# A change to a kernel

A Trainium2 kernel in Tile. Each change is traced through the code before it is run; then its result is given, and at the end why.

## The inputs

From the reference program:

~~~python
D_MODEL = 1024
BATCH = 1
SEQ = 2048
DEPTH = 1
MEM_LEN = 256
RMS_EPS = 1e-6
RW_HEADS = 8
RW_HEAD_DIM = 64
RW_WIDTH = RW_HEADS * RW_HEAD_DIM
DECAY_LORA = 64
AAA_LORA = 64
LNX_EPS = 64e-5
L2_EPS = 1e-12
SW_HEADS = 8
SW_KV_HEADS = 2
SW_GROUP = SW_HEADS // SW_KV_HEADS
SW_HEAD_DIM = 64
SW_WIDTH = SW_HEADS * SW_HEAD_DIM
SW_KV_WIDTH = SW_KV_HEADS * SW_HEAD_DIM
WINDOW = 128
BLOCK = 128
ROPE_THETA = 10000.0
NEG_INF = -1e30
X_HEADS = 4
X_HEAD_DIM = 128
X_WIDTH = X_HEADS * X_HEAD_DIM
N_BRANCHES = 3
IN_SPLITS = (RW_WIDTH, RW_WIDTH, RW_WIDTH, DECAY_LORA, AAA_LORA, RW_WIDTH,
             SW_WIDTH, SW_KV_WIDTH, SW_KV_WIDTH, SW_WIDTH,
             X_WIDTH, X_WIDTH,
             N_BRANCHES * D_MODEL)
IN_WIDTH = sum(IN_SPLITS)
kernel_name = 'hybrid_rwkv7_swa_sink_memxattn_gated'
~~~

The reference program's inputs, by name, type and shape:

~~~text
x: float32 [1, 2048, 1024]
mem: float32 [1, 256, 1024]
positions: int32 [1, 2048]
norm_g: float32 [1, 1024]
mem_norm_g: float32 [1, 1024]
w_in: float32 [1, 1024, 7552]
mu_rkv: float32 [1, 3, 512]
mu_wa: float32 [1, 2, 64]
w0: float32 [1, 512]
w2: float32 [1, 64, 512]
a0: float32 [1, 512]
a2: float32 [1, 64, 512]
k_k: float32 [1, 512]
k_a: float32 [1, 512]
r_k: float32 [1, 8, 64]
lnx_g: float32 [1, 512]
lnx_b: float32 [1, 512]
q_norm_g: float32 [1, 64]
k_norm_g: float32 [1, 64]
sinks: float32 [1, 8]
xq_norm_g: float32 [1, 128]
xk_norm_g: float32 [1, 128]
w_mem_kv: float32 [1, 1024, 1024]
w_proj_a: float32 [1, 512, 1024]
w_proj_b: float32 [1, 512, 1024]
w_proj_c: float32 [1, 512, 1024]
w_out: float32 [1, 1024, 1024]
~~~

## The kernel

This version passes the check below. Parts that the changes do not touch are left out, as marked.

~~~python
import math
from contextlib import ExitStack
import numpy as np
import concourse.bass as bass
import concourse.tile as tile
from concourse import mybir
F32 = mybir.dt.float32
F32R = mybir.dt.float32r
BF16 = mybir.dt.bfloat16
I32 = mybir.dt.int32
AF = mybir.ActivationFunctionType
ALU = mybir.AluOpType
AX = mybir.AxisListType
PSUM = bass.MemoryType.PSUM
T, D, M = 2048, 1024, 256
# ... lines 16 to 21 stand in the diff
DEC = 0.5 * math.exp(-0.5)
B_R, B_K, B_V, B_WA, B_ZA, B_Q, B_SK, B_SV, B_ZB, B_XQ, B_ZC, B_G = 0, 4, 8, 12, 13, 17, 21, 22, 23, 27, 31, 35
PV = {}
_n = 0
for _name, _w in (("norm_g", 8), ("mem_norm_g", 8), ("mu_r", 4), ("mu_k", 4), ("mu_v", 4), ("mu_wa", 1),
                  ("w0", 4), ("a0", 4), ("k_k", 4), ("k_a", 4), ("r_k", 4), ("lnx_g", 4), ("lnx_b", 4),
                  ("q_g", 1), ("k_g", 1), ("xq_g", 1), ("xk_g", 1)):
    PV[_name] = (_n, _w)
    _n += _w
NPV = _n
LAT = {"PE": 200, "DVE": 45, "ACT": 35, "POOL": 80, "SP": 30}
NAMES = {mybir.EngineType.PE: "PE", mybir.EngineType.DVE: "DVE", mybir.EngineType.Activation: "ACT",
         mybir.EngineType.Pool: "POOL", mybir.EngineType.SP: "SP"}
class Step:
    def __init__(self, ins, masks):
        self.ins, self.eng = ins, NAMES[ins.engine]
# ... lines 38 to 44 stand in the diff
        return isinstance(self.ins, mybir.InstDMA)
    @staticmethod
    def region(ap, masks):
        t, dims = ap.tensor, tuple(tuple(d) for d in ap.ap)
        if not hasattr(t, "source_name"):
            return None
        if t._space != bass.MemoryType.SB:
            return t.name, 1, 1, dims, t._space == PSUM, ap.dtype
        row = math.prod(list(t.shape)[1:])
        key = dims, ap.offset, row
        if key not in masks:
            p, f = divmod(ap.offset, row)
            m = 1 << f
            for st, n in reversed(dims[1:]):
                if st:
                    m = sum(m << st * i for i in range(n)) if st * n < 4096 else -1
            masks[key] = sum(1 << q for q in range(p // 32, (p + dims[0][1] - 1) // 32 + 1)), m
        return (t.name, *masks[key], dims, False, ap.dtype)
    def n(self, r):
        return math.prod(d[1] for d in r[3][1:])
    def cost_PE(self):
        out, mov, w = self.writes[0], *self.reads[:2]
        n = self.n(out)
# ... lines 68 to 89 stand in the diff
        two = len(self.reads) > 1
        self.dur = (1300 if n > 256 else 900 if n > 64 else 450 + 150 * n) if two else 180 + 0.8 * n
        self.busy = self.dur + 80
    def cost_SP(self):
        self.dur, self.busy = 2200, 420
def steps(instructions, manual, ahead=1000):
    out, masks, seen, byname, opener = [], {}, {}, {}, {}
    for ins in instructions:
        if isinstance(ins, mybir.BassTilePoolBoundary):
            continue
        s = Step(ins, masks)
        for rs, w in ((s.reads, False), (s.writes, True)):
            for name, parts, words, _, psum, _ in rs:
                s.before |= {q for q, w2, p2, m2 in seen.get(name, ()) if (w or w2 or psum) and q is not s and p2 & parts and m2 & words}
        for name, parts, words, *_ in s.reads:
            seen.setdefault(name, []).append((s, False, parts, words))
        for name, parts, words, *_ in s.writes:
            old = seen.setdefault(name, [])
            old[:] = [x for x in old if x[0] is s or x[2] & ~parts or x[3] & ~words] + [(s, True, parts, words)]
        s.before |= {byname[x] for x in manual.get(ins.name, ())}
        s.before |= {opener.setdefault(r[0], s) for r in s.writes + s.reads} - {s}
        for b in s.before:
            b.after.append(s)
        byname[ins.name] = s
        s.rank = len(out)
        if any(r[0].startswith("whl") and (s.bytes or r[5] == F32R) for r in s.writes):
            s.rank = max(s.rank - ahead, min(s.rank, 15))
        if s.eng != "PE" and any(r[4] for r in s.reads):
            s.rank -= 600
        if s.eng == "DVE" and s.writes and s.writes[0][0].startswith(("ibc", "Yi")):
            s.rank += 500
        out.append(s)
    return out
class Tag:
    def __init__(self, bufs):
        self.free, self.queue = [None] * bufs, []
def lay_out(tc, todo):
    metas = {tag: meta.bufs for p in tc.info.pools if p.space != bass.MemoryType.DRAM for tag, meta in p.tag_meta.items()}
    source = {t.name: t.source_name for t in tc.info.tiles}
# ... lines 129 to 134 stand in the diff
            if source[r[0]] in tags and r[0] not in opened:
                opened.add(r[0])
                s.opens.append(r[0])
                tags[source[r[0]]].queue.append(r[0])
    left = {name: len(u) for name, u in users.items()}
    heads = {tag: 0 for tag in tags}
    clock = {e: 0.0 for e in NAMES.values()}
    ready, parked = {e: {} for e in clock}, set()
    orders = {e: [] for e in clock}
    missing = {s: len(s.before) for s in todo}
    def seen_by(s, b):
        if b.eng == s.eng:
# ... lines 147 to 153 stand in the diff
                return None
# ... lines 155 to 160 stand in the diff
        if at is None:
            parked.add(s)
            ready[s.eng].pop(s, None)
        else:
            parked.discard(s)
            ready[s.eng][s] = max([at] + [seen_by(s, b) for b in s.before])
    last = {name: {} for name in users}
    for s in todo:
        if not missing[s]:
            offer(s)
    tile, fp32, wires = (128, 128), False, 0
    for _ in todo:
        best = None
        for e, rs in ready.items():
            if rs:
                at = max(clock[e], min(rs.values()))
                if best is None or at < best[0]:
                    best = at, e
        at, e = best
# ... lines 180 to 186 stand in the diff
            if s.dense and fp32:
                clock[e] += 95
            elif s.tile != tile and s.tile[1] < 128:
                clock[e] += 49
            tile, fp32 = s.tile, not s.dense
        else:
            clock[e] = at + s.busy
        s.end = at + s.dur
        if s.bytes:
            wires = s.end = max(wires, s.end) + s.bytes / 330
        del ready[e][s]
        orders[e].append(s)
        again = set()
        for name in s.opens:
# ... lines 201 to 203 left out
            again.add(tag)
        for name in {r[0] for r in s.reads + s.writes}:
            if e not in last[name] or last[name][e].end < s.end:
                last[name][e] = s
            left[name] -= 1
            if not left[name] and source[name] in tags:
                tags[source[name]].free.append(name)
                again.add(source[name])
        for a in s.after:
            missing[a] -= 1
            if not missing[a]:
                offer(a)
        if again:
# ... lines 217 to 224 stand in the diff
            tc.add_manual_dep(b.ins, a.ins.name, how, reason="order")
def build(tc, A, nsb=4):
    nc = tc.nc
    es = ExitStack()
    V, S, G, PE = nc.vector, nc.scalar, nc.gpsimd, nc.tensor
    def pool(name, bufs, **kw):
# ... lines 231 to 237 stand in the diff
    gp_ = pool("gp", NG)
    bp = pool("bp", 1)
    cp = pool("cp", 1)
    xp = pool("xp", 1)
    def g2(dt=F32, shape=(128, TB)):
        return gp_.tile(list(shape), dt, name="g2")
    ps = pool("ps", 1, space=PSUM)
    def mm_ps():
        return ps.tile([128, 512], F32, name="mm", bufs=2)
    def rw_ps():
        return ps.tile([128, 512], F32, name="rw", bufs=2)
    def s_ps():
        return ps.tile([128, 512], F32, name="as_", bufs=2)
    def o_ps():
        return ps.tile([128, 512], F32, name="oo", bufs=1)
    manual = {}
    def behind(later, earlier, done=False):
        manual.setdefault(later.ins.name, []).append(earlier.ins.name)
        tc.add_manual_dep(later.ins, earlier.ins.name, mybir.DependencyInfo(
            mybir.DependencyClass.Sync if done else mybir.DependencyClass.NoSync, mybir.DependencyReason.DATA), reason="order")
    def const(name, shape, src=None):
        t = (bp if name == "ident" else fp if name == "eye32" else cp).tile(shape, F32, name="c_" + name)
        nc.sync.dma_start(t, A[name] if src is None else src)
# ... lines 261 to 266 left out
    ident = const("ident", [128, 128])
# ... lines 268 to 274 left out
                xt = g2() if h else rp.tile([128, TB], F32, name="rt", bufs=NRT)
# ... lines 276 to 278 left out
    bones = const("bones", [128, 2])
# ... lines 280 to 283 left out
    def pcol(name, i=0):
        o, w = PV[name]
        return pv[:, o + i:o + i + 1]
# ... lines 287 to 295 left out
    def dcol(name, i=0):
        return dv[:, DV[name][0] + i:DV[name][0] + i + 1]
# ... lines 298 to 309 left out
    def rpow(out, in_, add, scale=1.0):
# ... lines 311 to 316 left out
    dp = pool("dp", 1, space=bass.MemoryType.DRAM)
    kept = {}
    def wblock(src, key=None):
        w = wp.tile([128, 2, 512], F32R, name="whl")
        if key in kept:
            nc.sync.dma_start(w.bitcast(F32), kept[key])
            return w[:, 0], w[:, 1]
        raw = wp.tile([128, 512], F32, name="whl")
        nc.sync.dma_start(raw, src)
        S.activation(w[:, 0], raw, AF.Copy)
        V.tensor_tensor(w[:, 1], raw, w[:, 0].bitcast(F32), op=ALU.subtract)
        if key is not None and nsb > 1:
            kept[key] = dp.tile([128, 2, 512], F32, name=f"k{len(kept)}")
            nc.sync.dma_start(kept[key], w.bitcast(F32))
        return w[:, 0], w[:, 1]
    def wtiles(src, k, key=None):
        for b in range(2):
            hi, lo = (t.rearrange("p (k c) -> p k c", k=k // 2) for t in wblock(src[:, b * 512:(b + 1) * 512], key and key + (b,)))
# ... lines 335 to 342 left out
    def norm_T(src_rows, ntile, g, hi, lo, ahead=None):
# ... lines 344 to 352 left out
        for h in range(0, ntile, 2):
            xs = ahead[h // 2] if ahead else load(h)
            for i, xt in zip((h, h + 1), xs):
                for u in range(2):
                    sq = rp.tile([128, 512], BF16, name="ibc", bufs=2)
                    if ahead and u:
                        V.tensor_tensor_reduce(sq, xt[u], xt[u], 1.0, 0.0, ALU.mult, ALU.add, ss[:, i, u:u + 1])
                    else:
                        S.activation(sq, xt[u], AF.Square, accum_out=ss[:, i, u:u + 1])
            V.tensor_tensor(rs[:, h:h + 2], ss[:, h:h + 2, 0], ss[:, h:h + 2, 1], op=ALU.add)
            rpow(rs[:, h:h + 2], rs[:, h:h + 2], EPS, 1.0 / D)
            for i, xt in zip((h, h + 1), xs):
                for u in range(2):
                    V.tensor_scalar(xt[u], xt[u], rs[:, i:i + 1], None, op0=ALU.mult)
            for k in range(0, 8, 2):
                pt = (s_ps if ahead and k % 4 else rw_ps)().rearrange("p (k t) -> p k t", k=2)
                for kk in range(2):
                    for i, xt in enumerate(xs):
                        PE.transpose(pt[:, kk, i * 128:(i + 1) * 128], xt[k // 4][:, (k + kk) % 4 * 128:(k + kk) % 4 * 128 + 128], ident)
                for kk in range(2):
                    o = slice(h * 128, (h + 2) * 128)
                    a, b = (t[(k + kk) // 2][:, (k + kk) % 2, o] if isinstance(t, list) else t[:, k + kk, o] for t in (hi, lo))
                    S.activation(a, pt[:, kk, :256], AF.Copy, scale=g[:, k + kk:k + kk + 1])
                    V.scalar_tensor_tensor(b, pt[:, kk, :256], g[:, k + kk:k + kk + 1], a.bitcast(F32), op0=ALU.mult, op1=ALU.subtract)
    def proj(blk, hT, n=TB):
        o = mm_ps()
        gemm3(o[:, :n], [(w, (hT[0][:, k, :n], hT[1][:, k, :n])) for k, w in enumerate(wtiles(A["w_in"][blk], 8, ("in", blk)))])
        return o
    def tok_stat(sq, nh, ntile, out):
# ... lines 382 to 387 stand in the diff
        w = 128 // nh
        rep = tmp()[:, :ntile * 128]
        V.tensor_copy(rep.rearrange("p (a b) -> p a b", b=w), st[:, :ntile * nh].unsqueeze(2).to_broadcast([128, ntile * nh, w]))
        for i in range(ntile):
            PE.transpose(out[:, i * 128:(i + 1) * 128], rep[:, i * 128:(i + 1) * 128], ident)
    cosT = bp.tile([128, TB], F32, name="cosT")
    sinT = bp.tile([128, TB], F32, name="sinT")
    def rope_tables(b):
        TWO_PI = 2 * math.pi
        parts, rest = [], TWO_PI
        for _ in range(3):
            m, e = math.frexp(rest)
            q = math.ldexp(math.floor(m * 512), e - 9)
            parts.append(q)
            rest -= q
        parts.append(float(np.float32(rest)))
        if True:
            o = slice(b * TB, (b + 1) * TB)
            pi = g2(I32)
            nc.sync.dma_start(pi, A["positions"][:, o].to_broadcast([128, TB]))
            an = g2()
            V.tensor_copy(an, pi)
            V.tensor_scalar(an, an, ropec[:, 0:1], None, op0=ALU.mult)
            ni = g2(I32)
# ... lines 412 to 414 left out
            for c in parts:
                V.scalar_tensor_tensor(an, nf, -c, an, op0=ALU.mult, op1=ALU.add)
            nj = g2(I32)
            V.tensor_scalar(nj, an, 1.0 / TWO_PI, None, op0=ALU.mult)
            V.tensor_copy(nf, nj)
            for c in parts:
                V.scalar_tensor_tensor(an, nf, -c, an, op0=ALU.mult, op1=ALU.add)
            V.tensor_scalar(an, an, math.pi, -math.pi, op0=ALU.min, op1=ALU.max)
            S.activation(nf, an, AF.Sin)
            V.tensor_scalar(sinT, nf, ropec[:, 1:2], None, op0=ALU.mult)
            S.activation(nf, an, AF.Sin, scale=0.5)
            V.tensor_tensor(nf, nf, nf, op=ALU.mult)
            V.tensor_scalar(cosT, nf, -2.0, 1.0, op0=ALU.mult, op1=ALU.add)
    HALVES = [(i + 16) % 32 for i in range(32)]
    def rope(out, u):
        sh = g2()
        V.stream_shuffle(sh, u, HALVES)
        V.tensor_tensor(u, u, cosT, op=ALU.mult)
        V.tensor_tensor(sh, sh, sinT, op=ALU.mult)
        V.tensor_tensor(out, u, sh, op=ALU.add)
    Kd = [dp.tile([128, 2, M], F32, name=f"mk{h}") for h in range(4)]
    Vd = dp.tile([128, 2, 512], F32, name="mv")
    def hT_tiles():
        return (hp.tile([128, 8, TB], F32R, name="hH"), hp.tile([128, 8, TB], F32R, name="hL"))
    def mem_norm():
# ... lines 440 to 445 stand in the diff
            o = mm_ps()[:, :M]
            gemm3(o, [(w, (mT[0][k], mT[1][k])) for k, w in enumerate(wtiles(A["w_mk"][h], 8))])
            sq = g2()[:, :M]
            S.activation(sq, o, AF.Square)
            kg = g2()[:, :M]
            S.activation(kg, o, AF.Copy, scale=dcol("xg"))
            kgs[h] = sq, kg
        def stats(h):
            st = s_ps()
            tok_stat(kgs[h][0], 1, 2, st)
            rs = xp.tile([128, 8], F32, name="st8", bufs=2)
# ... lines 457 to 459 left out
        def scaled(h):
# ... lines 461 to 464 left out
            km = rp.tile([128, 2, M], F32R, name="km", bufs=2)
            S.activation(km[:, 0], kg, AF.Copy)
            V.tensor_tensor(km[:, 1], kg, km[:, 0].bitcast(F32), op=ALU.subtract)
            nc.sync.dma_start(Kd[h], km.bitcast(F32))
        o = [o_ps(), s_ps()]
        for h in range(6):
# ... lines 471 to 480 left out
            for k in range(4 * h - 16, 4 * h - 12):
                wh, wl = wblock(A["w_mv"][k])
# ... lines 483 to 493 left out
    G.memset(carry[0], 0.0)
    Sst = bp.tile([128, 4, 64], F32, name="Sst")
    G.memset(Sst, 0.0)
    Pt = cp.tile([128, NC_, 65], F32, name="Pt")
    G.memset(Pt, 1.0)
    def chunks(t):
        return t.rearrange("p (c t) -> p c t", t=C)
    def shift(o, blk, mu, omu, sb, tag, bufs=1):
        t = rp.tile([128, TB], F32, name=tag, bufs=bufs)
        S.activation(t, o, AF.Copy, scale=omu)
        V.scalar_tensor_tensor(t[:, 1:], o[:, :TB - 1], mu, t[:, 1:], op0=ALU.mult, op1=ALU.add)
        V.scalar_tensor_tensor(t[:, 0:1], carry[sb % 2][:, blk:blk + 1], mu, t[:, 0:1], op0=ALU.mult, op1=ALU.add)
        V.tensor_copy(carry[1 - sb % 2][:, blk:blk + 1], o[:, TB - 1:TB])
        return t
    def tmp(tag="rt", bufs=NRT):
        return rp.tile([128, TB], F32, name=tag, bufs=bufs)
    EV, OD = slice(0, 64), slice(64, 128)
    pend = []
    def rwkv_prep(p, i, Z, sb, hT, lwla, group):
        def big(name):
            if not i:
                return rp.tile([128, NC_, 128], F32, name=name)
            t = wp.tile([128, NC_, 128], F32, name="whl")
            G.memset(t[:, 0, 0:1], 0.0)
# ... lines 518 to 532 stand in the diff
        S.activation(ta, pa, AF.Tanh, scale=0.5, bias=dcol("ha0", p))
        V.tensor_scalar(th, th, 1.0, None, op0=ALU.add)
        cum = tmp()
        V.tensor_tensor_scan(cum, smask, th, 0.0, ALU.mult, ALU.add)
        S.activation(Pt[:, :, 1:], chunks(cum), AF.Exp, scale=-DEC)
        Pl = xp.tile([128, NC_], F32, name="Pl", bufs=4)
        S.activation(Pl, Pt[:, :, C], AF.Copy)
        iP = tmp()
        S.activation(iP, cum, AF.Exp, scale=DEC)
        while pend:
# ... lines 543 to 545 left out
        S.activation(sq, k, AF.Square, scale=pcol("k_k", p))
        st = rw_ps()
        tok_stat(sq, 2, 4, st)
        rs = xp.tile([128, 8], F32, name="st8", bufs=2)
        V.tensor_scalar(rs, st[:, :8], 1e-24, None, op0=ALU.max)
        V.reciprocal(rs, rs)
        rs2 = rw_ps()
        bcast_T(rs2, rs, 2, 4)
        kkh = tmp()
        V.tensor_scalar(kkh, k, dcol("hk_k", p), None, op0=ALU.mult)
        t1 = tmp()
        V.tensor_tensor(chunks(t1), chunks(kkh), Pt[:, :, :C], op=ALU.mult)
        for Q, h in ((QE, EV), (QO, OD)):
            V.scalar_tensor_tensor(Q[h, :, :C], chunks(t1)[h], -2.0, chunks(rs2)[h], op0=ALU.mult, op1=ALU.mult)
        t2 = tmp()
        V.scalar_tensor_tensor(t2, ta, 1.0, kkh, op0=ALU.add, op1=ALU.mult)
        for s, h in ((0, EV), (1, OD)):
            V.tensor_tensor(bk[h, :, s], chunks(t2)[h], chunks(iP)[h], op=ALU.mult)
        f = tmp()
        S.activation(f, ta, AF.Identity, scale=dcol("hk_a", p), bias=dcol("ohk_a", p))
        V.tensor_tensor(k, k, f, op=ALU.mult)
        for s, h in ((1, EV), (0, OD)):
            V.tensor_tensor(bk[h, :, s], chunks(k)[h], chunks(iP)[h], op=ALU.mult)
        rpj = proj(B_R + p, hT)
# ... lines 570 to 577 stand in the diff
            for c in range(4):
                for (Q, h, oh), g in zip(two, gs):
                    PE.matmul(g[:, c], BK[h, c0 + c], Q[h, c0 + c], start=True, stop=True)
            for (Q, h, oh), g in zip(two, gs):
                V.tensor_tensor(AB[h, c0:c0 + 4], g[h], gmask[h].unsqueeze(1).to_broadcast([64, 4, 128]), op=ALU.mult)
                V.tensor_tensor(Q[oh, c0:c0 + 4], g[oh], gmask[oh].unsqueeze(1).to_broadcast([64, 4, 128]), op=ALU.mult)
        Nc = rp.tile([128, NC_, 32], F32, name="Nc")
        for q in range(4):
            qs = slice(32 * q, 32 * q + 32)
            S.activation(Nc[qs], AB[qs, :, 32 * (q % 2):32 * (q % 2) + 32], AF.Copy)
        yield 6.862
        Y = rp.tile([128, NC_, 32], F32, name="Yi")
        V.tensor_copy(Y, eye32.unsqueeze(1).to_broadcast([128, NC_, 32]))
        for s in range(31):
            n = 31 - s
            bc = rp.tile([128, NC_, 32], F32, name="ibc", bufs=2)
            V.stream_shuffle(bc[:, :, :n], Nc[:, :, s + 1:], [s] * 32)
            V.tensor_tensor(bc[:, :, :n], bc[:, :, :n], Y[:, :, s:s + 1].to_broadcast([128, NC_, n]), op=ALU.mult)
            V.tensor_tensor(Y[:, :, s + 1:], Y[:, :, s + 1:], bc[:, :, :n], op=ALU.add)
        yield 18.909
        X = rp.tile([128, NC_, 32], F32, name="ibc", bufs=2)
        V.transpose(X.rearrange("p a b -> p (a b)"), Y.rearrange("p a b -> p (a b)"))
        for q in range(4):
            qs = slice(32 * q, 32 * q + 32)
# ... lines 602 to 613 stand in the diff
        halves = [(slice(b, b + 32), slice(b + 32, b + 64)) for b in (0, 64)]
        for c in range(NC_):
            for u, l in halves:
# ... lines 617 to 628 stand in the diff
        Zc = Z[:, i].rearrange("p e (c o) v -> p e c o v", o=2)
        for o, h in enumerate((EV, OD)):
            S.activation(Zc[OD, 0, :, o], pv_[h, :, 0], AF.Copy)
            S.activation(Zc[EV, 1, :, o], pv_[h, :, 1], AF.Copy)
        for c in range(NC_):
            for u, l in halves:
                PE.matmul(po[u, c], R[l, c], Y[l, c], start=True, stop=True)
        for u, l in halves:
            S.activation(AB[u, :, 32:64], po[u, :NC_], AF.Copy)
# ... lines 638 to 644 stand in the diff
        HH = [(i, e, h, g) for i, g in enumerate(group) for e, h in ((0, EV), (1, OD))]
        ycs = []
        def burst(ms, prev=None, after=()):
            for m in ms:
                for u in after:
                    behind(m, u, True)
                if prev:
                    behind(m, prev)
                after, prev = (), m
            return prev
        def yslot(i, c, e):
            return yps[OD if (c + e) % 2 else EV, i, c % per // 2, e]
        def from_u(c):
            return [PE.matmul(yslot(i, c, e), g[2][h, c, C:], Z[h, i, e, c], start=False, stop=i == n - 1 and c % per == per - 1) for i, e, h, g in HH]
        upds = []
        for c in range(NC_):
            if c % per == 0:
                yps = ps.tile([128, n, per // 2, 2, C], F32, name="yps", bufs=1)
            pw = rw_ps()[:, :n * C].rearrange("p (i t) -> p i t", i=n)
            prev = burst([PE.matmul(pw[h, i], g[1][e][:, c, :C], Z[:, i, e, c], start=True, stop=True) for i, e, h, g in HH], None, upds)
            burst([PE.matmul(yslot(i, c, e), g[1][e][:, c, C:], Z[:, i, e, c], start=i == 0 and c % per == 0, stop=False) for i, e, h, g in HH], prev)
            W = rp.tile([128, n, C], F32, name="W", bufs=1)
            V.tensor_copy(W, pw)
            SP = rp.tile([128, n, C], F32, name="SP", bufs=1)
            for i, e, h, g in HH:
                S.activation(SP[h, i], Z[h, i, e, c], AF.Copy, scale=g[4][h, c:c + 1])
            pu = rw_ps()[:, :n * C].rearrange("p (i t) -> p i t", i=n)
            prev = burst([PE.matmul(pu[h, i], g[2][h, c, :C], W[h, i], start=True, stop=True) for i, e, h, g in HH])
            if c % per:
                prev = burst(from_u(c - 1), prev)
# ... lines 675 to 681 stand in the diff
            if c % per == per - 1:
                burst(from_u(c), prev, upds[:1])
                mean = xp.tile([128, 8], F32, name="st8", bufs=2)
                V.tensor_reduce(mean, yps.rearrange("p i t e v -> p (i t e) v"), axis=AX.X, op=ALU.add)
                V.tensor_scalar(mean, mean, 1.0 / C, None, op0=ALU.mult)
                for i in range(n):
                    if c < per:
                        ycs.append(tmp())
                    V.tensor_tensor(chunks(ycs[i])[:, c // per * per:(c // per + 1) * per], yps[:, i].rearrange("p t e v -> p (t e) v"),
                                    mean[:, i * per:(i + 1) * per].unsqueeze(2).to_broadcast([128, per, C]), op=ALU.subtract)
        for (p, _, _, _, _, yt), yc in zip(group, ycs):
            ysq = tmp()
            S.activation(ysq, yc, AF.Square)
            var = xp.tile([128, 8], F32, name="var", bufs=2)
            V.tensor_reduce(var, chunks(ysq), axis=AX.X, op=ALU.add)
            rpow(var, var, 64e-5, 1.0 / C)
            z = silu2(B_ZA + p, hT)
            def rest(p=p, yt=yt, yc=yc, var=var, z=z):
                V.tensor_tensor(chunks(yc), chunks(yc), var.unsqueeze(2).to_broadcast([128, NC_, C]), op=ALU.mult)
                pt = rw_ps()
                for i in range(4):
                    PE.transpose(pt[:, i * 128:(i + 1) * 128], yc[:, i * 128:(i + 1) * 128], ident)
                yn = tmp()
                S.activation(yn[EV], pt[EV], AF.Identity, scale=dcol("hlnx_g", p)[EV], bias=dcol("hlnx_b", p)[EV])
                yo, po_ = (t.rearrange("p (i a t) -> p i a t", a=2, t=C) for t in (yn[OD], pt[OD]))
# ... lines 707 to 716 left out
        S.activation(t, o, AF.Tanh, scale=0.5)
        V.scalar_tensor_tensor(t, t, 1.0, o, op0=ALU.add, op1=ALU.mult)
# ... lines 719 to 723 left out
        V.tensor_tensor(b, y, a.bitcast(F32), op=ALU.subtract)
        yh.append(a)
        yl.append(b)
    def cross_head(h, sb, hT, yh, yl):
# ... lines 728 to 734 left out
        V.tensor_tensor(ql, o, qh.bitcast(F32), op=ALU.subtract)
# ... lines 736 to 745 left out
        for t2 in range(2):
            sp = s_ps().rearrange("p (a m) -> p a m", a=2)
            for i in range(2):
                tk = slice((2 * t2 + i) * 128, (2 * t2 + i + 1) * 128)
# ... lines 750 to 779 left out
        V.tensor_tensor(z, oo, z, op=ALU.mult)
# ... lines 781 to 795 left out
        S.activation(kg, kp, AF.Copy, scale=pcol("k_g"))
# ... lines 797 to 804 left out
        V.tensor_tensor(kg, kg, bc, op=ALU.mult)
# ... lines 806 to 824 left out
        S.activation(qg, qp, AF.Copy, scale=pcol("q_g"))
# ... lines 826 to 866 left out
        V.tensor_scalar(dn, dn, 2.0, None, op0=ALU.mult)
# ... lines 868 to 886 left out
        V.tensor_tensor(z, ops_, z, op=ALU.mult)
# ... lines 888 to 892 left out
        S.activation(t, gp, AF.Tanh, scale=0.5)
        return t
    def merge(i, yh, yl, accs, hT, first=False, orange=range(8), gates=None):
        for o in orange:
            yield 3.718
            w = [t.rearrange("p (k c) -> p k c", k=4) for t in wblock(A["w_proj"][i, o], ("proj", i, o))]
# ... lines 899 to 901 left out
            if first:
                acc = mp.tile([128, TB], F32, name="mB")
                V.scalar_tensor_tensor(acc, g, 1.0, pp, op0=ALU.add, op1=ALU.mult)
                accs.append(acc)
            else:
                V.scalar_tensor_tensor(g, g, 1.0, pp, op0=ALU.add, op1=ALU.mult)
                V.tensor_tensor(accs[o], accs[o], g, op=ALU.add)
    def output(sb, accs):
        mh, ml = [], []
        for o in range(8):
            a = g2(F32R)
            S.activation(a, accs[o], AF.Copy)
            b = mp.tile([128, TB], F32R, name="mB")
            V.tensor_tensor(b, accs[o], a.bitcast(F32), op=ALU.subtract)
            mh.append(a)
# ... lines 917 to 930 stand in the diff
                V.scalar_tensor_tensor(xr, op[tt], 0.5, xr, op0=ALU.mult, op1=ALU.add)
                nc.scalar.dma_start(A["out"][rows, n * 512:(n + 1) * 512], xr)
    def masks():
        for t, n in ((gmask, "gmask"), (amask, "amask")):
            full = g2()[:, :t.shape[1]]
            nc.sync.dma_start(full, A[n])
            G.tensor_copy(t, full)
    def x_norm(sb):
        t = hT_tiles()
        norm_T(lambda i: A["x"][sb * TB + i * 128:sb * TB + (i + 1) * 128, :], 4, pcols("norm_g"), *t, ahead=None if sb else x0)
# ... lines 941 to 953 stand in the diff
        def stream_r():
            n = 2 if sb else 1
            for p0 in range(0, 4, n):
                group, Z = [], rp.tile([128, 2, 2, NC_, C], F32, name="Z")
                for p in range(p0, p0 + n):
                    yield from rwkv_prep(p, p - p0, Z, sb, hT, lwla, group)
                yield from rwkv_chain(group, Z, hT, yas)
            while pend:
                pend.pop(0)()
            yield 0.412
        def stream_f():
            for h in range(4):
                yield from cross_head(h, sb, hT, *yc_)
            rope_tables(sb)
            yield from swa_kv(sb, hT)
            yield 6.938
            for j in range(4):
                yield from weave(swa_pair(j, sb, hT, *yb), merge(2, *yc_, accs, hT, first=True, orange=(2 * j, 2 * j + 1)))
            yield from merge(1, *yb, accs, hT)
            for o in range(8):
                gates.append(gate(0, o, hT))
# ... lines 975 to 979 left out
        for _ in weave(stream_r(), slower(stream_f(), 1.531)):
# ... lines 981 to 983 left out
        for _ in merge(0, *ya, accs, hT, gates=gates):
# ... lines 985 to 994 left out
        live.sort(key=lambda x: x[:2])
# ... lines 996 to 1006 left out
def perm64():
    return np.concatenate([np.r_[0:16], np.r_[32:48], np.r_[16:32], np.r_[48:64]])
def host(inputs):
    f = np.float32
    g = {k: np.asarray(v)[0] if k not in ("x", "mem", "positions") else np.asarray(v) for k, v in inputs.items()}
    pm = perm64()
    w = g["w_in"]
    cols = np.arange(w.shape[1])
    for base, n in ((2176, 8), (2688, 2)):
        cols[base:base + 64 * n] = (base + 64 * np.arange(n)[:, None] + pm[None, :]).ravel()
    w = w[:, cols]
    A = {}
    A["w_in"] = w.reshape(8, 128, 59, 128).transpose(2, 1, 0, 3).reshape(59, 128, 1024)
    A["w_proj"] = np.stack([g["w_proj_" + b].reshape(4, 128, 8, 128).transpose(2, 1, 0, 3).reshape(8, 128, 512) for b in "abc"])
    A["w_out"] = g["w_out"].reshape(8, 128, 2, 512).transpose(2, 0, 1, 3)
    A["w_mk"] = g["w_mem_kv"][:, :512].reshape(8, 128, 4, 128).transpose(2, 1, 0, 3).reshape(4, 128, 1024)
    A["w_mv"] = g["w_mem_kv"][:, 512:].reshape(8, 128, 512)
    A["x"] = g["x"][0]
    A["mem"] = g["mem"][0]
    A["positions"] = g["positions"]
    pvs = {"norm_g": g["norm_g"], "mem_norm_g": g["mem_norm_g"], "mu_r": g["mu_rkv"][0], "mu_k": g["mu_rkv"][1],
           "mu_v": g["mu_rkv"][2], "mu_wa": g["mu_wa"].reshape(-1), "w0": g["w0"], "a0": g["a0"], "k_k": g["k_k"],
           "k_a": g["k_a"], "r_k": g["r_k"].reshape(-1), "lnx_g": g["lnx_g"], "lnx_b": g["lnx_b"],
           "q_g": np.tile(g["q_norm_g"][pm], 2), "k_g": np.tile(g["k_norm_g"][pm], 2),
# ... lines 1031 to 1037 stand in the diff
    kj = np.arange(256)[None, :]
    A["amask"] = np.where((kj > pI) & (kj <= pI + 128), 0.0, -1e30).astype(f)
    A["bones"] = (pI // 64 == np.arange(2)[None, :]).astype(f)
    A["eye32"] = (pI % 32 == np.arange(32)[None, :]).astype(f)
    ch = pm[np.arange(128) % 64]
    inv = INV[ch % 32]
    A["ropec"] = np.stack([inv, np.where(ch < 32, -1.0, 1.0).astype(f)], axis=1)
    return {k: np.ascontiguousarray(v) for k, v in A.items()}
INV = (10000.0 ** (-np.arange(32) / 32)).astype(np.float32)
# ... lines 1047 to 1053 stand in the diff
        A[n] = nc.dram_tensor("in_" + n, a.shape, mybir.dt.from_np(a.dtype), kind="ExternalInput").ap()
    A["out"] = nc.dram_tensor("out_0", (T, D), F32, kind="ExternalOutput").ap()
    with tile.TileContext(nc) as tc:
        build(tc, A)
    r = run_bass_kernel_spmd(nc, [arrays], core_ids=[0])
    return r.results[0]["out_0"].reshape(1, T, D)
~~~

## The check

Each version is built for the chip and then run in the instruction-level simulator with its race detector on. The run must end, and the outputs must be finite and agree with the reference within bounds. A version can fail by a data race, a semaphore race, a deadlock, NaN or inf, wrong values, a read of memory that it has not written, or a refusal by the build. The simulator fills memory that was never written with NaN and refuses most reads of bytes that still belong to an earlier tile. Tile gives a tile its slot at its first write; tiles of one tag take their slots in the order in which the code first writes them, while other ready work may be reordered; a deadlock over slots is found when the kernel is built. The race detector takes semaphore waits and drains, with what follows from them, as order. Queue order serves between TensorE's matmuls and transposes, except in the row-tile case below; on another engine it does not order a compute instruction's write after an earlier compute instruction's read, whatever the distance. It also counts as data races, when nothing orders them, two engines on one PSUM bank and 32-partition quadrant, reads included; two matmuls from different row tiles of one tiling mode into one bank and quadrant; and two Pool instructions in which different Q7 cores both read or both write the same 16 partitions, the cores being counted from each operand's start partition. A wait on an engine's compute instruction covers its earlier compute instructions. Most reads of SBUF or PSUM bytes last written under another tensor's name are refused, padding included.

## Change 1, to the kernel above

~~~diff
--- before.py
+++ after.py
@@ -16,6 +16,8 @@
 TB = 512
 NG = 12
 NRT = 6
+PASSES = 3
+RING = 10
 C = 64
 NC_ = TB // C
 EPS = 1e-6
@@ -38,7 +40,7 @@
         self.reads, self.writes = ([self.region(a.bass_ap, masks) for a in aps if getattr(a, "bass_ap", None) is not None]
                                    for aps in (ins.ins, ins.outs))
         self.reads, self.writes = ([r for r in l if r] for l in (self.reads, self.writes))
-        self.before, self.after, self.opens, self.end = set(), [], [], None
+        self.before, self.after, self.opens, self.end, self.held = set(), [], [], None, set()
         self.bytes = 512 * self.n((self.writes + self.reads)[0]) if self.is_dma() else 0
         getattr(self, "cost_" + ("SP" if self.bytes else self.eng))()
     def is_dma(self):
@@ -68,22 +70,26 @@
         self.tile = tuple(128 if r[3][0][1] > 64 else 64 if r[3][0][1] > 32 else 32 for r in (mov, out))
         self.dense = mov[5] == F32R
         if self.dense:
-            self.busy = 14 + 0.424 * n
+            self.busy = max(110, 13.5 + 0.417 * n)
         elif self.ins.is_transpose:
-            self.busy = 108 if self.tile[0] == 128 else 55
+            self.busy = 109 if self.tile[0] == 128 else 63
         elif self.tile[1] == 128:
-            self.busy = 223 + max(0, n - 128) * 1.7 if self.tile[0] == 128 else 175 + max(0, n - 128) * 0.9
+            self.busy = 223 + max(0, n - 128) * 1.7
         else:
-            self.busy = max(58, 0.86 * n)
+            self.busy = max(58, 0.86 * n) if self.tile[1] > 32 else 34
         self.dur = max(270, self.busy + 160)
     def cost_ACT(self):
         r = self.reads[0]
-        self.dur = (170 if r[4] else 206) + 0.83 * self.n(r) + 90 * (len(self.reads) - 1 + len(self.writes) - 1)
+        self.dur = (170 if r[4] else 206) + 0.83 * self.n(r) + 90 * max(0, len(self.reads) - 1)
+        if self.ins.func == AF.Sin:
+            self.dur += 1300
         self.busy = self.dur - 85
     def cost_DVE(self):
         r, two = self.reads[0] if self.reads else self.writes[0], sum(self.n(x) > 1 for x in self.reads) > 1
         slow = two or r[4] or type(self.ins).__name__ not in ("InstTensorScalarPtr", "InstTensorCopy", "InstMemset")
         self.dur = 155 + (1.05 if slow else 0.53) * self.n(r) + 30 * (len(self.reads) - 1)
+        if getattr(self.ins, "is_tensor_tensor_scan", False):
+            self.dur = 150 + 2.1 * self.n(r)
         self.busy = max(60, self.dur - 85)
     def cost_POOL(self):
         n = self.n(self.writes[0])
@@ -129,6 +135,7 @@
     tags = {tag: Tag(b) for tag, b in metas.items()}
     users, opened = {}, set()
     for s in todo:
+        s.opens, s.held = [], set()
         for name in {r[0] for r in s.reads + s.writes}:
             users.setdefault(name, []).append(s)
         for r in s.writes:
@@ -147,7 +154,7 @@
             return 0 if s.eng == "PE" else b.end + 30
         return b.end + LAT[s.eng]
     def room(s):
-        at = 0.0
+        at, s.held = 0.0, set()
         for name in s.opens:
             t = tags[source[name]]
             if t.queue[heads[source[name]]] != name or not t.free:
@@ -155,6 +162,7 @@
             old = t.free[0]
             if old:
                 at = max([at] + [seen_by(s, b) for b in last[old].values()])
+                s.held = s.held | set(last[old].values())
         return at
     def offer(s):
         at = room(s)
@@ -180,7 +188,7 @@
         can = [s for s, t in ready[e].items() if t <= at]
         s = min(can, key=lambda s: s.rank)
         if e == "PE":
-            s = min(can, key=lambda s: (s.dense, fp32 and s.tile != tile, s.rank))
+            s = min(can, key=lambda s: (fp32 and s.tile != tile, s.rank))
             if s.tile != tile:
                 at += 95
             clock[e] = at + s.busy
@@ -217,8 +225,38 @@
             for a in [a for rs in (parked, *ready.values()) for a in rs if any(source[n] in again for n in a.opens)]:
                 offer(a)
     return orders
+def latest(orders):
+    due = {}
+    for l in orders.values():
+        for s in l:
+            due[s] = float("inf")
+    final = max(s.end for s in due)
+    following = {}
+    for l in orders.values():
+        for a, b in zip(l, l[1:]):
+            following[a] = b
+    back = {}
+    for s in due:
+        for b in s.before | s.held:
+            back.setdefault(b, []).append(s)
+    for s in sorted(due, key=lambda s: -(s.end - s.dur)):
+        t = final - s.dur
+        if s in following and s.eng == "PE":
+            t = min(t, due[following[s]] - max(s.busy, following[s].end - following[s].dur - (s.end - s.dur) if s.eng == "PE" and False else s.busy))
+        for a in back.get(s, ()):
+            t = min(t, due[a] - s.dur - (0 if a.eng == s.eng == "PE" else 30 if a.eng == s.eng else LAT[a.eng]))
+        due[s] = t
+    return due
 def order(tc, manual):
-    orders = lay_out(tc, steps(list(tc.nc.cur_bb.bb.instructions), manual))
+    todo = steps(list(tc.nc.cur_bb.bb.instructions), manual)
+    tries = []
+    for _ in range(PASSES):
+        orders = lay_out(tc, todo)
+        tries.append((max(s.end for l in orders.values() for s in l), len(tries), orders))
+        due = latest(orders)
+        for s in todo:
+            s.rank = due[s]
+    orders = min(tries, key=lambda t: t[:2])[2]
     how = mybir.DependencyInfo(mybir.DependencyClass.NoSync, mybir.DependencyReason.DATA)
     for l in orders.values():
         for a, b in zip(l, l[1:]):
@@ -231,7 +269,7 @@
         return es.enter_context(tc.tile_pool(name=name, bufs=bufs, **kw))
     fp = pool("fp", 1)
     hp = pool("hp", 1)
-    wp = pool("wp", 8)
+    wp = pool("wp", RING)
     rp = pool("rp", 1)
     yp = pool("yp", 4)
     mp = pool("mp", 9)
@@ -382,6 +420,8 @@
         rhs = bones if nh == 2 else ones1
         for i in range(ntile):
             PE.matmul(out[:, i * nh:(i + 1) * nh], sq[:, i * 128:(i + 1) * 128], rhs, start=True, stop=True)
+    bones2 = cp.tile([128, 128], F32R, name="bones2")
+    V.tensor_copy(bones2.rearrange("p (a b) -> p a b", b=64), bones.unsqueeze(2).to_broadcast([128, 2, 64]))
     ones1 = cp.tile([128, 1], F32, name="ones1")
     V.memset(ones1, 1.0)
     def bcast_T(out, st, nh, ntile):
@@ -440,6 +480,24 @@
         m4 = [[mp.tile([128, 2, M], F32R, name="mB") for _ in range(4)] for _ in range(2)]
         norm_T(None, 2, pcols("mem_norm_g"), *m4, ahead=[mem0])
         return [[t[k // 2][:, k % 2] for k in range(8)] for t in m4]
+    LRd = dp.tile([128, 4, 512], F32, name="lr")
+    def low_rank():
+        for i, h, l in ((0, EV, OD), (1, OD, EV)):
+            raw, hi, lo = g2(), g2(F32R), g2(F32R)
+            nc.sync.dma_start(raw, A["w2a2"][i])
+            S.activation(hi, raw, AF.Copy)
+            G.memset(lo[l].bitcast(F32), 0.0)
+            V.tensor_tensor(lo[h], raw[h], hi[h].bitcast(F32), op=ALU.subtract)
+            for u, t in ((0, hi), (1, lo)):
+                nc.sync.dma_start(LRd[:, 2 * i + u], t.bitcast(F32))
+    def low_split(t):
+        out = []
+        for h, l in ((EV, OD), (OD, EV)):
+            x = rp.tile([128, TB], F32R, name="lr%d" % len(out))
+            S.activation(x[h], t[h], AF.Copy)
+            V.tensor_tensor(x[l], t[h], x[h].bitcast(F32), op=ALU.subtract)
+            out.append(x)
+        return out
     def mem_kv(mT):
         kgs, sts = {}, {}
         def keys(h):
@@ -518,15 +576,14 @@
             return t
         QE, QO, AB, BK = (big(n) for n in ("QE", "QO", "AB", "BK"))
         bk = BK.rearrange("p c (s t) -> p c s t", t=C)
-        bkT = BK.rearrange("p c f -> p (c f)").rearrange("p (e c t) -> p e c t", e=2, t=C)
         kp = proj(B_K + p, hT)
         k = shift(kp, B_K + p, pcol("mu_k", p), dcol("omu_k", p), sb, "rk_")
-        w2a2 = xp.tile([128, 128], F32, name="rep", bufs=2)
-        nc.sync.dma_start(w2a2, A["w2a2"][:, p * 128:(p + 1) * 128])
-        pw = rw_ps()
-        PE.matmul(pw, w2a2[EV], lwla[EV], start=True, stop=True)
-        pa = rw_ps()
-        PE.matmul(pa, w2a2[OD], lwla[OD], start=True, stop=True)
+        w4 = xp.tile([128, 4, 128], F32R, name="w4", bufs=2)
+        nc.sync.dma_start(w4.bitcast(F32), LRd[:, :, p * 128:(p + 1) * 128])
+        pw, pa = rw_ps(), rw_ps()
+        for i, o in enumerate((pw, pa)):
+            for u in range(2):
+                PE.matmul(o, w4[:, 2 * i + u], lwla[i], start=u == 0, stop=u == 1)
         th = tmp()
         S.activation(th, pw, AF.Tanh, scale=0.5, bias=dcol("hw0", p))
         ta = tmp()
@@ -570,8 +627,16 @@
         r = shift(rpj, B_R + p, pcol("mu_r", p), dcol("omu_r", p), sb, "rr_")
         for Q, h in ((QE, EV), (QO, OD)):
             V.tensor_tensor(Q[h, :, C:], chunks(r)[h], Pt[h, :, 1:], op=ALU.mult)
-        V.tensor_tensor(r, r, k, op=ALU.mult)
+        V.scalar_tensor_tensor(r, r, dcol("hr_k", p), k, op0=ALU.mult, op1=ALU.mult)
+        rkh, rkl = (rp.tile([128, TB], F32R, name="rt", bufs=NRT) for _ in range(2))
+        S.activation(rkh, r, AF.Copy)
+        V.tensor_tensor(rkl, r, rkh.bitcast(F32), op=ALU.subtract)
         yield 12
+        pb = rw_ps()
+        PE.matmul(pb, bones2, rkh, start=True, stop=False)
+        PE.matmul(pb, bones2, rkl, start=False, stop=True)
+        yt = yp.tile([128, TB], F32, name="ya")
+        S.activation(yt, pb, AF.Copy)
         for c0 in range(0, NC_, 4):
             two = ((QE, EV, OD), (QO, OD, EV))
             gs = [rw_ps().rearrange("p (c t) -> p c t", c=4) for _ in two]
@@ -602,12 +667,11 @@
             S.activation(AB[qs, :, 32 * (q % 2):32 * (q % 2) + 32], Y[qs], AF.Copy)
         vp = proj(B_V + p, hT)
         v = shift(vp, B_V + p, pcol("mu_v", p), dcol("omu_v", p), sb, "rk_")
-        pks = [chunks(rw_ps()) for _ in range(2)]
+        pks = [rw_ps().rearrange("p (c t) -> p c t", c=4) for _ in range(2)]
         for c in range(NC_):
-            for pk, h in zip(pks, (EV, OD)):
-                PE.transpose(pk[:, c], BK[h, c], ident[h, h])
-        for e in range(2):
-            S.activation(bkT[:, e], pks[e], AF.Copy)
+            PE.transpose(pks[c // 4][:, c % 4], BK[:, c], ident)
+        for k in range(2):
+            S.activation(BK[:, 4 * k:4 * k + 4], pks[k], AF.Copy)
         R = rp.tile([128, NC_, 32], F32, name="ibc", bufs=2)
         pr = rw_ps().rearrange("p (c t) -> p c t", t=32)
         po = pr[:, NC_:]
@@ -617,12 +681,7 @@
                 PE.matmul(pr[l, c], AB[u, c, 32:64], X[u, c], start=True, stop=True)
         for u, l in halves:
             V.tensor_copy(R[l], pr[l, :NC_])
-        pb = rw_ps()
-        rkb = xp.tile([128, 2, 64], F32, name="rep", bufs=2)
-        V.tensor_scalar(rkb, bones.unsqueeze(2).to_broadcast([128, 2, 64]), dcol("hr_k", p), None, op0=ALU.mult)
-        PE.matmul(pb, rkb.rearrange("p a b -> p (a b)"), r, start=True, stop=True)
-        yt = yp.tile([128, TB], F32, name="ya")
-        V.tensor_tensor(yt, pb, v, op=ALU.mult)
+        V.tensor_tensor(yt, yt, v, op=ALU.mult)
         pv_ = rw_ps().rearrange("p (c e v) -> p c e v", c=NC_ // 2, e=2)
         for c in range(NC_ // 2):
             PE.transpose(pv_[:, c].rearrange("p e v -> p (e v)"), v[:, 2 * c * C:2 * (c + 1) * C], ident)
@@ -638,7 +697,7 @@
         yield 2.967
         for e, h in ((0, EV), (1, OD)):
             S.activation(Z[h, i, e, 0], Sst[h, p], AF.Copy)
-        group.append((p, (QE, QO), AB, bkT, Pl, yt))
+        group.append((p, (QE, QO), AB, BK, Pl, yt))
     def rwkv_chain(group, Z, hT, yas):
         n = len(group)
         per = NC_ // n
@@ -675,7 +734,7 @@
             V.tensor_copy(Z[EV, :n, 0, c], pu[EV])
             upd = V.tensor_copy(Z[OD, :n, 1, c], pu[OD])
             pS = rw_ps()[:, :n * C].rearrange("p (i t) -> p i t", i=n)
-            prev = burst([PE.matmul(pS[h, i], g[3][:, e, c], Z[:, i, e, c], start=True, stop=True) for i, e, h, g in HH], prev, [upd])
+            prev = burst([PE.matmul(pS[h, i], g[3][:, c, h], Z[:, i, e, c], start=True, stop=True) for i, e, h, g in HH], prev, [upd])
             upds = [V.scalar_tensor_tensor(Sst[h, g[0]] if c == NC_ - 1 else Z[h, i, e, c + 1], pS[h, i], g[4][h, c:c + 1], SP[h, i], op0=ALU.mult, op1=ALU.add)
                     for i, e, h, g in HH]
             yield 4.247
@@ -917,14 +976,20 @@
             ml.append(b)
         for n in range(2):
             op = [mm_ps(), s_ps(), mm_ps(), s_ps()]
-            for k in range(8):
-                wh, wl = wblock(A["w_out"][n, k], ("out", n, k))
+            last = n == 1 and sb == nsb - 1
+            ws = [wblock(A["w_out"][n, k], ("out", n, k)) for k in range(8)] if last else None
+            def add(k, tt, wh, wl):
+                tk = slice(tt * 128, (tt + 1) * 128)
+                PE.matmul(op[tt], mh[k][:, tk], wh, start=k == 0, stop=False)
+                PE.matmul(op[tt], mh[k][:, tk], wl, start=False, stop=False)
+                PE.matmul(op[tt], ml[k][:, tk], wh, start=False, stop=k == 7)
+            for k in range(0 if last else 8):
+                w = wblock(A["w_out"][n, k], ("out", n, k))
                 for tt in range(4):
-                    tk = slice(tt * 128, (tt + 1) * 128)
-                    PE.matmul(op[tt], mh[k][:, tk], wh, start=k == 0, stop=False)
-                    PE.matmul(op[tt], mh[k][:, tk], wl, start=False, stop=False)
-                    PE.matmul(op[tt], ml[k][:, tk], wh, start=False, stop=k == 7)
+                    add(k, tt, *w)
             for tt in range(4):
+                for k in range(8 if last else 0):
+                    add(k, tt, *ws[k])
                 rows = slice(sb * TB + tt * 128, sb * TB + (tt + 1) * 128)
                 xr = g2()
                 nc.scalar.dma_start(xr, A["x"][rows, n * 512:(n + 1) * 512])
@@ -941,13 +1006,15 @@
         return t
     mT = mem_norm()
     hT = x_norm(0)
+    low_rank()
     masks()
     for _ in mem_kv(mT):
         pass
     for sb in range(nsb):
         wa = proj(B_WA, hT)
-        lwla = shift(wa, B_WA, pcol("mu_wa"), dcol("omu_wa"), sb, "lwla")
+        lwla = shift(wa, B_WA, pcol("mu_wa"), dcol("omu_wa"), sb, "rt", NRT)
         S.activation(lwla[EV], lwla[EV], AF.Tanh)
+        lwla = low_split(lwla)
         yas = []
         ya, yb, yc_ = ([], []), ([], []), ([], [])
         accs = []
@@ -1031,7 +1098,7 @@
            "xq_g": g["xq_norm_g"], "xk_g": g["xk_norm_g"]}
     A["pv"] = np.concatenate([pvs[n].reshape(PV[n][1], 128).T for n in PV], axis=1)
     A["sinks"] = np.broadcast_to(g["sinks"][None, :], (128, 8))
-    A["w2a2"] = np.concatenate([g["w2"], g["a2"]], axis=0)
+    A["w2a2"] = np.stack([np.concatenate([g[n], g[n]], axis=0) for n in ("w2", "a2")])
     A["ident"] = np.eye(128, dtype=f)
     pI, cI = np.arange(128)[:, None], np.arange(128)[None, :]
     A["gmask"] = np.where(cI < 64, pI % 64 < cI, pI % 64 <= cI - 64).astype(f)
@@ -1047,7 +1114,7 @@
 def kernel(**inputs):
     import concourse.bacc as bacc
     from concourse.bass_utils import run_bass_kernel_spmd
-    nc = bacc.Bacc("TRN2", target_bir_lowering=False, num_devices=1)
+    nc = bacc.Bacc("TRN2", target_bir_lowering=False, num_devices=1, dynamic_dma_scratch_size=1024)
     arrays, A = {}, {}
     for n, a in host(inputs).items():
         arrays["in_" + n] = a
~~~

### Trace

1. The hunks, in order.
- Constants `PASSES = 3`, `RING = 10`.
- `Step.held`, cost figures, `room`, `latest` and a three-pass `order`: only the ranks that choose the NoSync order edges.
- `wp` (tag `whl`) goes from 8 to 10 slots.
- New `bones2`, F32R [128,128] in `cp`, written by a VectorE copy.
- `low_rank`: DRAM tile `LRd` [128,4,512] and six `g2` tiles, with a GpSimd memset on `lo[l]`. `low_split`: tags `lr0`, `lr1`, F32R.
- `rwkv_prep`: `w4` loaded from `LRd`, two matmuls each into `pw` and `pa`. New `rkh`, `rkl` in tag `rt`, `pb` moved earlier, `yt` written earlier. Full 128-wide transposes of `BK`, copied back into `BK`.
- `rwkv_chain`: `g[3][:, c, h]` replaces `g[3][:, e, c]`.
- `output`: the last half holds eight weight blocks at once.
- `lwla` moves to tag `rt`, host `w2a2` becomes [2,128,512], DMA scratch 1024 bytes.

2. Low-rank arithmetic. For i = 0, `raw` is w2 stacked twice, `hi` is [Wh; Wh], and `lo` has EV = Wl, OD = 0. `lr0` has EV = th, OD = tl. The two matmuls give Wh·th + Wh·tl + Wl·th, started by `start=u == 0`. For i = 1, `h` = OD: `lr1` has OD = th, EV = tl, and `lo` has OD = Wl, EV = 0, the same three terms for a2. `LRd[:, 2 * i + u]` matches `w4[:, 2 * i + u]`, and all four planes are stored before the first `w4` load in code order. Both halves of every tile are written.

3. Operands in step 2. `V.tensor_tensor(x[l], t[h], x[h].bitcast(F32), ...)` reads two SBUF inputs that both start at `h`, so the same-quadrant rule for VectorE inputs holds; only the output starts in the other half. The memset writes `lo[l]` through a float32 view, and `lo` is read only by a DMA through a float32 view, so no cast DMA arises. `w4.bitcast(F32)` loads float32 to float32 on SP. GpSimd touches SBUF only. The two memsets write separate `g2` tiles, OD then EV, so no 16 partitions are shared.

4. Bonus term. Old: `rkb[p, a, b] = bones[p, a]·hr_k[p]`, contracted with r·k. New: `r = (r·hr_k)·k`, split into hi and lo, contracted with `bones2[p, a·64+b] = bones[p, a]`. The sum is the same. `bones2` is written once at set-up, before any `rwkv_prep`. `yt` is written by ScalarE from `pb`, then multiplied by `v` in place.

5. Transposes. The old `bkT[:, e, c]` was the transpose of `BK[h, c]` (64×128 to 128×64). The new `pks[c // 4][:, c % 4]` is `BK[:, c]` transposed, 128×128, so columns `h` hold the transpose of `BK[h, c]`; `g[3][:, c, h]` is that block. For c = 0..3 bank one fills 4×128 = 512 columns, for c = 4..7 bank two. The copy into `BK[:, 0:4]` overwrites words read by transposes 0..3 and by the gram matmuls; these are tracked accesses of one tile, for which Tile emits the waits. The row-tiled pair of transposes is gone.

6. PSUM tag `rw`, two slots. `pw`, `pa` are freed by their Tanh reads. `pb` is read by `S.activation(yt, pb, AF.Copy)`, which needs a `ya` slot; `gs[0]` takes the other slot and `gs[1]` needs `pb` or `gs[0]` free. So does `yt` get a slot earlier than one is free? `yp` has 4 slots and the printed code takes one `ya` per p, four per sb. The previous block's four are last used by `merge(0, ...)` at the latest, which needs nothing from this block's `rw` tiles. Whether lines 707 to 723 also allocate `ya` is left out.

7. Tag `rt`, six slots, first writes in code order: th, ta, cum, iP, sq, rep, kkh, t1, t2, f, rkh, rkl. `rkh` is the eleventh and `rkl` the twelfth. By then iP was last read in the `bk` writes, and kkh, t1, t2, f were consumed, all ahead in code. Earlier, at the `pend` drain, the held tiles are two `yc`, ta, iP and `yn`: five, if `silu2`'s z lies outside `rt` (lines left out). `lwla` in `rt` dies in `low_split`, before th. With bufs 1, `lr0` and `lr1` of the next sb follow the fourth p's matmuls. No cycle appears in the printed lines.

8. Tag `whl` in the last output half (sb = 3, n = 1). Are eight blocks plus staging tiles more than 10? Keys `("out", 1, k)` were stored at sb = 0 because `nsb > 1`, so `key in kept` returns before `raw` is allocated: eight tiles. The second group's QE, QO, AB, BK are consumed by the chain by then. 8 ≤ 10. The banks `op` are mm, as_, mm, as_: 2 and 2 slots. Each tt runs k = 0..7 with `start=k == 0` on its own bank, and `range(0 if last else 8)` stops a double add.

9. SBUF. A `whl` slot is [128,2,512] four-byte words, 4096 bytes, so two more add 8192. `lr0` and `lr1` add 4096, the tag `lwla` removes 2048, `w4` adds 2×2048 = 4096, `bones2` 512, and `rep` loses up to 1024. Net growth is 8192 + 4096 − 2048 + 4096 + 512 − 1024 = 13824 bytes. The Trainium skill's page "SBUF — State Buffer" gives a 16 KiB DMA-descriptor scratch for GpSimd-issued DMAs; 1024 frees 15360 bytes, 1536 more than the growth. Every printed `dma_start` is on sync or scalar. The full total cannot be formed; several tiles are left out.

10. Ordering code. `orders` comes from a simulated run in which each step is issued only after its `before` set and with a slot free, so each pass's edges follow one feasible sequence; ranks only pick among ready steps. `s.opens` is reset per pass. The chosen `orders` lists are separate objects per pass. `self.ins.func` sits in `cost_ACT`, which scalar DMAs skip through `"SP" if self.bytes`; the printed ScalarE work is all `activation`. In `latest`, a tie leaves `due` at infinity inside a `min` with a finite value, so every result is finite.

11. Weighing. No fault is certain in the printed lines. The possible ones rank as: a build refusal on space or on the memset into a float32r tile, then a slot cycle in `rt` or `ya` through lines left out, then a race exposed by the new order. The riskiest new access is the overwrite of `BK` with its own transpose; it is closed by `S.activation(BK[:, 4 * k:4 * k + 4], pks[k], AF.Copy)` reading the bank that the four transposes of those same columns wrote. The forecast is a pass.

Verdict before the run: it passes the check (chance of passing: 66 in 100).

### Result

The version read memory that it had not written, or went out of bounds.

~~~text
RuntimeError: Attempt to read data for sbuf tensor Z_732 (id: 135) accessed memory that's uninitialized
~~~

## Trying a fix

The message names the tile `Z_732` (id 135): bytes of it are read that nothing wrote. `rwkv_prep(p, i, Z, ...)` uses its argument `i` as the place of the pair in `Z`. The change adds `for i, o in enumerate((pw, pa)):` to its body, which leaves `i` at 1. `Zc = Z[:, i]` and `S.activation(Z[h, i, e, 0], Sst[h, p], AF.Copy)` come later, so every call fills plane 1. At `sb` 0 the group has `n = 1`, and `rwkv_chain` reads plane 0 in `Z[:, i, e, c]`, never written. At later `sb` both pairs would overwrite plane 1. The repair has to keep the argument until `Z` is filled; renaming the loop variable does it at the source. The new `for k in range(2)` likewise hides the tile `k`, with no printed later read; it is renamed too.

~~~diff
--- before.py
+++ after.py
@@ -582,7 +582,7 @@
         nc.sync.dma_start(w4.bitcast(F32), LRd[:, :, p * 128:(p + 1) * 128])
         pw, pa = rw_ps(), rw_ps()
-        for i, o in enumerate((pw, pa)):
+        for lr, o in enumerate((pw, pa)):
             for u in range(2):
-                PE.matmul(o, w4[:, 2 * i + u], lwla[i], start=u == 0, stop=u == 1)
+                PE.matmul(o, w4[:, 2 * lr + u], lwla[lr], start=u == 0, stop=u == 1)
         th = tmp()
         S.activation(th, pw, AF.Tanh, scale=0.5, bias=dcol("hw0", p))
@@ -671,6 +671,6 @@
         for c in range(NC_):
             PE.transpose(pks[c // 4][:, c % 4], BK[:, c], ident)
-        for k in range(2):
-            S.activation(BK[:, 4 * k:4 * k + 4], pks[k], AF.Copy)
+        for b4 in range(2):
+            S.activation(BK[:, 4 * b4:4 * b4 + 4], pks[b4], AF.Copy)
         R = rp.tile([128, NC_, 32], F32, name="ibc", bufs=2)
         pr = rw_ps().rearrange("p (c t) -> p c t", t=32)
~~~

With `i` kept, `n = 1` fills and reads plane 0, and `n = 2` fills planes 0 and 1, as before the change. The low-rank matmuls still take `lwla[0]` and `lwla[1]` with planes 0 to 3 of `w4`. No tile, slot or byte is added, and the build already accepted the space. The renamed variables move some `Z` dependencies, so the computed order changes. A race that the early stop hid, or a wrong value in the in-place `BK` transpose, remains possible. Chance of passing: 80 in 100.

The patched version passed the check.

The run confirms that the fault is gone and that the build, the order and the values hold in the simulator; the patched version was not run on a chip. Renaming `i` to `lr` cures the fault: the writes of `Z` take the pair's own index again. It adds no order and gives up no part of the change. The second rename, `k` to `b4`, was not tested alone and mends no printed read.

## Why change 1 failed

The deciding rule is Python's, not the chip's: a `for` loop rebinds a parameter of the same name, and the last value stays after the loop. Before the change these lines were safe because nothing printed reassigned `i` between entry and the writes of `Z`; `big` tests `i` too, but its calls stand before the loop.

A chip would be harmed too (not run): the chain would compute on stale SBUF bytes.

The trace in hindsight. Step 2 read the faulty loop and checked only its inside: "`LRd[:, 2 * i + u]` matches `w4[:, 2 * i + u]`". It took `i` for a fresh name, though the signature of `rwkv_prep` and the later uses of `i` are printed.

No step visited the writers of `Z`, although step 5 examined the other operand of a matmul that reads it. Running p = 0 at sb = 0 by hand gives `i` = 0 on entry, 1 after the loop, and 0 in the chain's reads.

Step 11's "No fault is certain in the printed lines" is false, since this fault occurs on every schedule. The byte sums of step 9 (13824, 15360, 1536) recount correctly. Step 11's possible faults were not met in the patched version's run.

To carry over. When a change adds a `for` loop inside a kernel-building function, compare its loop variables with the function's parameters and earlier local names, and follow every later use of a shared name to the tile or index that it selects.
